# A change to a kernel

A Trainium2 kernel in Tile. Each change is traced through the code before it is run; then its result is given, and at the end why.

## The inputs

From the reference program:

~~~python
D_MODEL = 1024
BATCH = 1
SEQ = 1024
DEPTH = 2
EPS = 1e-6
ROPE_THETA = 10000.0
MASK_VALUE = -1e30
DN_HEADS = 4
DN_DK = 128
DN_DV = 128
DN_CONV = 4
DN_CHUNK = 64
SC_CHANNELS = 512
SC_CONV = 3
HG_HEADS = 4
HG_DK = 128
HG_DV = 128
HG_CHUNK = 64
SWA_PATTERNS = ((128, 1), (512, 4), (2048, 16))
SWA_HEADS = 4
SWA_DH = 128
FFN_HIDDEN = -(-8 * D_MODEL // (3 * 256)) * 256
DN_W = DN_HEADS * DN_DK
DN_VW = DN_HEADS * DN_DV
AB_SPLITS = (2 * DN_W + DN_VW, DN_VW, DN_HEADS, DN_HEADS, SC_CHANNELS, SC_CHANNELS, SC_CHANNELS)
AB_IN = sum(AB_SPLITS)
AB_OUT = DN_VW + SC_CHANNELS
HG_W = HG_HEADS * HG_DK
HG_VW = HG_HEADS * HG_DV
SWA_W = len(SWA_PATTERNS) * SWA_HEADS * SWA_DH
CD_SPLITS = (HG_W, HG_W, HG_VW, HG_VW, SWA_W, SWA_W, SWA_W)
CD_IN = sum(CD_SPLITS)
CD_OUT = HG_VW + SWA_HEADS * SWA_DH
N_EVEN = (DEPTH + 1) // 2
N_ODD = DEPTH // 2
kernel_name = 'hybrid_deltanet_shortconv_hgrn2_dilated_swa'
_drawn_inputs = setup_inputs
def setup_inputs(seed: int = 0) -> dict:
    key = jax.random.key(seed)
    keys = iter(jax.random.split(key, 24))
    f32 = jnp.float32
    def dense(shape, fan_in):
        return jax.random.normal(next(keys), shape, f32) * (fan_in ** -0.5)
    def gain(shape):
        return 1.0 + 0.02 * jax.random.normal(next(keys), shape, f32)
    x = jax.random.normal(next(keys), (BATCH, SEQ, D_MODEL), f32)
    norm_mix_g = gain((DEPTH, D_MODEL))
    norm_ffn_g = gain((DEPTH, D_MODEL))
    norm_final_g = gain((D_MODEL,))
    ab_w_in = dense((N_EVEN, D_MODEL, AB_IN), D_MODEL)
    dn_conv_w = dense((N_EVEN, DN_CONV, 2 * DN_W + DN_VW), DN_CONV)
    dn_a_log = jnp.log(jax.random.uniform(next(keys), (N_EVEN, DN_HEADS), f32, 1.0, 16.0))
    dt = jnp.exp(jax.random.uniform(next(keys), (N_EVEN, DN_HEADS), f32, math.log(1e-3), math.log(1e-1)))
    dn_dt_bias = dt + jnp.log(-jnp.expm1(-dt))
    dn_norm_g = gain((N_EVEN, DN_DV))
    sc_conv_w = dense((N_EVEN, SC_CONV, SC_CHANNELS), SC_CONV)
    ab_w_out = dense((N_EVEN, AB_OUT, D_MODEL), AB_OUT)
    cd_w_in = dense((N_ODD, D_MODEL, CD_IN), D_MODEL)
    hg_lower_bounds = 0.1 * jax.random.normal(next(keys), (N_ODD, HG_W), f32)
    hg_norm_g = gain((N_ODD, HG_DV))
    cd_w_out = dense((N_ODD, CD_OUT, D_MODEL), CD_OUT)
    ffn_w_gate = dense((DEPTH, D_MODEL, FFN_HIDDEN), D_MODEL)
    ffn_w_up = dense((DEPTH, D_MODEL, FFN_HIDDEN), D_MODEL)
    ffn_w_down = dense((DEPTH, FFN_HIDDEN, D_MODEL), FFN_HIDDEN)
    return {'x': x, 'norm_mix_g': norm_mix_g, 'norm_ffn_g': norm_ffn_g, 'norm_final_g': norm_final_g,
            'ab_w_in': ab_w_in, 'dn_conv_w': dn_conv_w, 'dn_a_log': dn_a_log, 'dn_dt_bias': dn_dt_bias,
            'dn_norm_g': dn_norm_g, 'sc_conv_w': sc_conv_w, 'ab_w_out': ab_w_out,
            'cd_w_in': cd_w_in, 'hg_lower_bounds': hg_lower_bounds, 'hg_norm_g': hg_norm_g,
            'cd_w_out': cd_w_out, 'ffn_w_gate': ffn_w_gate, 'ffn_w_up': ffn_w_up, 'ffn_w_down': ffn_w_down}
def setup_inputs(seed=0):
    import zlib
    import numpy as np
    out = dict(_drawn_inputs(seed))
    spreads = {}
    factors = {'norm_ffn_g': 3.262, 'norm_final_g': 2.998, 'dn_norm_g': 7.178, 'hg_norm_g': 8.0}
    for name, (base, spread) in spreads.items():
        noise = np.random.default_rng([zlib.crc32(name.encode()), seed]).standard_normal(out[name].shape)
        drawn = base * np.exp(spread * noise) if base else spread * noise
        out[name] = jnp.asarray(drawn.astype(out[name].dtype))
    for name, factor in factors.items():
        out[name] = (out[name] * factor).astype(out[name].dtype)
    return out
~~~

## The kernel

This version passes the check below. Parts that the changes do not touch are left out, as marked.

~~~python
from contextlib import ExitStack
import numpy as np
import concourse.bass as bass
import concourse.tile as tile
from concourse import mybir
from concourse._compat import with_exitstack
F32 = mybir.dt.float32
F32R = mybir.dt.float32r
I32 = mybir.dt.int32
AF = mybir.ActivationFunctionType
ALU = mybir.AluOpType
PSUM = bass.MemoryType.PSUM
DRAM = bass.MemoryType.DRAM
MULT, ADD, SUB, MAX, MIN = ALU.mult, ALU.add, ALU.subtract, ALU.max, ALU.min
P = 128
T_LEN = 1024
DM = 1024
KT = DM // P
NH = 2
HT = 512
# ... lines 21 to 23 left out
NF = 22
KH = KT // 2
ND = 4 * (NF // 2) * P
SB = 256
PAIRS = [(None, h) for h in range(4)] + [(p, h) for p in (1, 2, 0) for h in range(4)]
VSETS = (8, 10, 44, 46)
# ... lines 30 to 37 left out
    for layer in range(2):
        n += [("g", layer, f) for f in range(NF)] + [("u", layer, f) for f in range(NF)]
    return {k: i for i, k in enumerate(n)}
W_AT = weight_chunks()
@with_exitstack
def hybrid_trunk_kernel(ctx: ExitStack, tc: tile.TileContext, x_t, w_all, w_down, w_ba, vecs, c_f, c_i, c_rope, out):
    nc = tc.nc
    V, S, G, T = nc.vector, nc.scalar, nc.gpsimd, nc.tensor
    dma = nc.sync.dma_start
    def pool(name, side="left", space=None):
        kw = {} if space is None else {"space": space}
        if space is None:
            kw["side"] = side
        if space is not DRAM:
            kw["reuse_waits"] = "tile"
        return tc.tile_pool(name=name, bufs=1, **kw)
    hnp = ctx.enter_context(pool("hnp"))
    ring = ctx.enter_context(pool("ring", side="right"))
# ... lines 56 to 73 left out
    def psu():
        return ps.tile([P, HT], F32, tag="u", name="psu", bufs=3)
    def psm():
        return ps.tile([P, HT], F32, tag="m", name="psm", bufs=3)
    def split(hi, lo, src, eng=V):
        S.copy(hi, src)
        eng.tensor_tensor(lo, src, hi.bitcast(F32), op=SUB)
    def unit():
        return ring.tile([P, 2, DM], F32R, tag="w", name="w", bufs=4)
# ... lines 83 to 86 left out
            raw = ring.tile([P, DM], F32, tag="raw", name="raw", bufs=2)
# ... lines 88 to 94 left out
    def mm3(o, terms, first=True, last=True, late=False, **kw):
# ... lines 96 to 109 left out
    def proj(w, hn, order=range(KT), o=None, first=True, last=True, late=False):
        o = psu() if o is None else o
        mm3(o, [(w[0][:, k, :], w[1][:, k, :], hk(hn, 0, k), hk(hn, 1, k)) for k in order], first, last, late)
        return o
    def quarter(pool_=None, name="hn"):
        p, n = (hnp, 8) if pool_ is None else (pool_, 6)
        return tuple(p.tile([P, KH, HT], F32R, tag="hn", name=name + "hl"[z], bufs=n) for z in range(2))
# ... lines 117 to 119 left out
    vsum = dr.tile([4, 2, P, DM], F32, name="vsum")
    class Trunk:
# ... lines 122 to 129 left out
        def begin(self, half, src, ds=range(KT)):
# ... lines 131 to 136 left out
        def at(self, half, d):
            return self.h[half][d // KH][:, d % KH, :]
        def piece(self, half, d, eng=None, cols=ALL, n=None, alone=True):
# ... lines 140 to 153 left out
        def sums(self, half, cols=ALL, ahead=0):
# ... lines 155 to 177 left out
        def rms(self, half, cols=ALL, ahead=0):
# ... lines 179 to 198 left out
        def scale(self, half, row, pb, ks=range(KT)):
# ... lines 200 to 202 left out
        def norm(self, half, row, dg=None):
            pb = self.spread(self.rms(half) if dg is None else dg)
            hn = [quarter(), quarter()]
# ... lines 206 to 209 left out
    def splits(q, src, ks=((0, 2), (2, 4)), eng=V):
# ... lines 211 to 220 left out
    class Up:
        def __init__(self, layer, left):
# ... lines 223 to 225 left out
            self.sums_d = dr.tile([4, P, ND], F32, name=f"sd{layer}")
# ... lines 227 to 233 left out
        def raw(self, kind, f, spare=False):
            t = self.left.tile([P, DM], F32, tag="spare", name="raw", bufs=1) if spare else \
                ring.tile([P, DM], F32, tag="raw", name="raw", bufs=2)
# ... lines 237 to 242 left out
        def part(self, f, src, left, right, later=None, u=None):
# ... lines 244 to 261 left out
        def sums_late(self, a, b, s):
            G.tensor_tensor(b[:, :HT], a[:, :HT], b[:, :HT], op=SUB)
            G.tensor_tensor(a[:, HT:], a[:, HT:], s[:, :HT], op=SUB)
# ... lines 265 to 272 left out
        def prod(self, o, f, name, b, first=True, last=True, ks=range(KH), late=False):
            w = self.units[f][name]
            mm3(o, [(w[0][:, k, :], w[1][:, k, :], b[0][:, k, :], b[1][:, k, :]) for k in ks], first, last, late,
                skip_group_check=True)
        def p1(self, f, b, late=False):
            self.x[f] = psu()
            self.prod(self.x[f], f, "a11", b, late=late)
# ... lines 280 to 282 left out
        def snap(self, f):
            g = self.g1[f] = self.gate()
            S.copy(g, self.x[f])
# ... lines 286 to 294 left out
        def p5(self, f, t1, z):
            self.z[f] = z
            self.prod(z, f, "s1", t1, late=f == 2)
        def kept(self, left, name):
            if left:
                return self.scratch(name)
            return self.right.tile([P, HT], F32, tag="kr", name=name, bufs=2)
        def p6(self, f, t2):
            self.prod(self.x[f], f, "s2", t2, first=False)
            s = self.u2[f] = self.kept(f < 3, "u2")
            S.copy(s, self.x[f])
        def p7(self, f, t3):
            self.prod(self.x[f], f, "s3", t3, first=False)
        def add22(self, f):
            c = self.c22[f] = self.kept(f >= 3, "c22")
            S.copy(c, self.x[f])
            V.tensor_tensor(c, c, self.z[f], op=ADD)
        def hidden(self):
            return self.right.tile([P, HT], F32, tag="hid", name="hid", bufs=4)
        def end21(self, f, t4):
            x = self.x.pop(f)
            self.prod(x, f, "a22", t4, first=False)
            h = self.first.pop() if self.first else self.hidden()
            V.tensor_tensor(h, self.g1.pop(f), x, op=MULT)
            dma(self.hid[0, f], h)
            self.tiles[f] = [h]
        def end12(self, f, b22):
            z = self.z.pop(f)
            self.prod(z, f, "s4", b22, first=False)
            del self.units[f]
            h = self.hidden()
            V.tensor_tensor(h, self.u2.pop(f), z, op=ADD)
            S.activation(h, h, AF.Silu)
            G.tensor_tensor(h, h, self.c22.pop(f), op=MULT)
            self.late.append(lambda: dma(self.hid[1, f], h))
            self.tiles[f].append(h)
        def end(self, f, t4, b22):
            self.end21(f, t4)
            self.end12(f, b22)
            self.late.pop()()
# ... lines 335 to 340 left out
        def combine(self, f):
            g = f - NF // 2
            if g < 0:
                h0, h1 = self.tiles.pop(f)
                V.tensor_tensor(h0, h1, h0, op=SUB)
                dma(self.ts[0, f], h0)
                return
            (h0, h1), (t2, t3) = self.tiles.pop(f), self.mid.pop(f)
            V.tensor_tensor(t2, h1, t2, op=SUB)
            V.tensor_tensor(t3, h1, t3, op=SUB)
            V.tensor_tensor(h0, h0, t2, op=SUB)
# ... lines 352 to 379 stand in the diff
            self.part(f, src, left, right, todo.append, u)
            return todo[0]
        def run(self, tr, row, b11, b21, hx, close, left, right):
            E = mybir.EngineType
            with tc.manual_schedule(engines={E.PE, E.DVE, E.Activation, E.Pool}):
                b22, t3, t4 = self.turn(tr, row, b11, b21, hx, close, left, right)
            t1, t2 = self.t12
            with tc.manual_schedule(engines={E.PE, E.DVE, E.Activation, E.Pool, E.SP}):
                self.p7(2, t3)
                for f in range(3, NF - 1):
                    self.pair(f, b11, b21, b22, t1, t2, t3, t4)
                self.last_pair(b11, b21, b22, t1, t2, t3, t4, hx)
# ... lines 392 to 398 stand in the diff
            if f == 3:
                a, b, s = self.w3
                self.sums_late(a, b, s)
                self.combine(0)
                self.part_b(3, s)
# ... lines 404 to 418 left out
            if f > 3:
                self.block_load()
            s = self.sums(an, bn)
            self.end21(f - 1, t4)
# ... lines 423 to 435 stand in the diff
            self.part_c(n, bn)
            self.a = an
            self.p7(f, t3)
        def last_pair(self, b11, b21, b22, t1, t2, t3, t4, hx):
            f = NF - 1
            raws = []
            def spare():
                return self.left.tile([P, DM], F32, tag="spare", name="raw", bufs=1)
            def other():
                return self.left.tile([P, DM], F32, tag="s", name="raw", bufs=1)
            def turn():
                return ring.tile([P, DM], F32, tag="raw", name="raw", bufs=2)
# ... lines 448 to 451 left out
            def operand(p=None):
                raw, n = raws.pop(0)
                q = (p or hnp).tile([P, KH, HT], F32R, tag="hn", name="hidq", bufs=6 if p else 8)
                split(q[:, 0:n, :], q[:, 2:2 + n, :], raw)
                self.lead.append(q)
            def ask_w(raw):
                i = len(self.lead_w) * DM
                dma(raw, w_down[self.layer][0, 0][:, i:i + DM])
                self.lead_w.append(raw)
            def weight(i):
                u = unit()
                split(u[:, 0, :], u[:, 1, :], self.lead_w[i])
                self.lead_w[i] = u
            self.p1(f, b11)
            ask(0, spare())
            ask(1, other())
            self.add22(f - 1)
# ... lines 469 to 476 left out
            ask_w(spare())
            self.add11(f, g)
            self.gate11(f)
            self.end21(f - 1, t4)
# ... lines 481 to 484 left out
            self.end12(f - 1, b22)
            operand()
            ask_w(turn())
            self.late.pop()()
# ... lines 489 to 491 left out
            ask_w(spare())
# ... lines 493 to 496 left out
            self.add22(f)
# ... lines 498 to 501 left out
            x = self.bank = psu()
            for k in range(NF // 2):
                w, b = self.lead_w[k // 8], self.lead[k // 2]
                c = slice(k % 8 * P, k % 8 * P + P)
                mm3(x, [(w[:, 0, c], w[:, 1, c], b[:, k % 2, :], b[:, 2 + k % 2, :])], k == 0, k == NF // 2 - 1,
                    skip_group_check=True)
            self.end(f, t4, b22)
        def turn(self, tr, row, b11, b21, hx, close, left, right):
            def sub(eng, dst, x, y):
                eng.tensor_tensor(dst, x, y, op=SUB)
            xa = hx.tile([P, 2, DM], F32, tag="hn", name="xa", bufs=6)
            xu = hx.tile([P, 2, DM], F32R, tag="hn", name="xu", bufs=6)
            for i, kind in enumerate("gu"):
# ... lines 515 to 517 left out
            u0, g0 = (ring.tile([P, DM], F32, tag="raw", name="raw", bufs=2) for _ in range(2))
# ... lines 519 to 522 left out
            split(xu[:, 0, :], xu[:, 1, :], sa)
# ... lines 524 to 547 left out
            t1, b22 = quarter(name="t1"), quarter(name="b22")
# ... lines 549 to 629 left out
    class Local(Up):
        def __init__(self, left):
# ... lines 632 to 634 left out
            self.b12 = dr.tile([P, KH, HT], F32, name="b12")
# ... lines 636 to 677 left out
        def decay(self, f, step):
# ... lines 679 to 698 left out
            else:
                y, c = self.decays[u][1:]
                if step == 4:
                    V.tensor_tensor(c, c, y, op=SUB)
                elif step == 5:
                    S.activation(y, y, AF.Exp, scale=-1.0)
                elif step == 6:
# ... lines 706 to 713 left out
        def rope(self, f, i, half, src):
            r = (None, 4, 16)[PAIRS[f][0]]
            t = slice(half * HT, (half + 1) * HT)
            sw = self.right.tile([P, HT], F32, tag="sw", name="sw", bufs=2)
            S.copy(sw[0:64], src[64:128])
            S.copy(sw[64:128], src[0:64])
# ... lines 720 to 731 left out
        def copy22(self, f):
            c = self.c22[f] = self.right.tile([P, HT], F32, tag="c", name="c", bufs=2)
            S.copy(c, self.x[f])
        def add22(self, f):
            c = self.c22.pop(f)
            if self.turned(f):
                b = self.c22[f] = psm()
                V.tensor_tensor(b, c, self.z[f], op=ADD)
            else:
                V.tensor_tensor(c, c, self.z[f], op=ADD)
                self.silu2(f, 1, c, c)
        def rope22(self, f):
            if f in self.c22:
                self.rope(f, 1, 1, self.c22.pop(f))
            else:
                self.flush()
# ... lines 748 to 759 left out
        def end21(self, f, t4):
            self.prod(self.x[f], f, "a22", t4, first=False)
# ... lines 762 to 768 left out
        def end12(self, f, b22):
            self.prod(self.z[f], f, "s4", b22, first=False)
            del self.units[f]
# ... lines 772 to 783 left out
        def run(self, tr, row, b11, b21, hx, close, left, right):
            self.early(hx)
            E = mybir.EngineType
            engines = {E.PE, E.DVE, E.Activation, E.Pool}
            with tc.manual_schedule(engines=engines):
                b22, t3, t4 = self.turn(tr, row, b11, b21, hx, close, left, right)
            t1, t2 = self.t12
            with tc.manual_schedule(engines=engines | {E.SP}):
# ... lines 792 to 817 stand in the diff
            split(u[:, 0, :], u[:, 1, :], self.vraw[i])
            self.vu.append(u if i >= 14 else u.rearrange("p z (k e) -> p z k e", k=2))
        def rows(self, last, b11, b21, b22, t1, t2, t3, t4):
            def prod(o, i, q, j, ks=range(KH), first=False, end=False):
                t = slice(j * P, (j + 1) * P)
                mm3(o, [(q[0][:, k, t], q[1][:, k, t], self.vu[i + k // 2][:, 0, k % 2], self.vu[i + k // 2][:, 1, k % 2])
                        for k in ks], first, end, skip_group_check=True)
            def store(i, half, j, tile):
# ... lines 826 to 898 stand in the diff
                    store(3, 1, j, u2[j])
# ... lines 900 to 915 stand in the diff
            self.copy22(f - 1)
            self.decay(f - 1, 2)
            self.decay(f - 1, 3)
            if not last:
# ... lines 920 to 926 stand in the diff
            self.part_b(f, self.s)
            self.sums_late(self.a, self.b, self.s)
            self.p2(f, b21, psm())
            g = self.snap(f)
            self.rope22(f - 1)
            self.decay(f - 1, 5)
            self.decay(f, 0)
            self.end21(f - 1, t4)
# ... lines 935 to 938 left out
            self.end12(f - 1, b22)
            self.p6(f, t2)
            self.rope21(f - 1)
            self.part_d(f, self.a)
# ... lines 943 to 948 stand in the diff
            self.decay(f - 1, 7)
# ... lines 950 to 957 stand in the diff
                self.a, self.b = an, bn
            if f == 3:
                self.bounds()
            self.store()
            self.p7(f, t3)
        def early(self, hx):
            def sub(eng, dst, x, y):
                eng.tensor_tensor(dst, x, y, op=SUB)
            xa = hx.tile([P, 2, DM], F32, tag="hn", name="xa", bufs=6)
            xu = hx.tile([P, 2, DM], F32R, tag="hn", name="xu", bufs=6)
            u0, g0 = (ring.tile([P, DM], F32, tag="raw", name="raw", bufs=2) for _ in range(2))
            dma(g0, self.source("g", 0))
            for i, kind in enumerate("gu"):
# ... lines 971 to 978 left out
            split(xu[:, 0, :], xu[:, 1, :], sa)
# ... lines 980 to 986 left out
        def turn(self, tr, row, b11, b21, hx, close, left, right):
            def sub(eng, dst, x, y):
                eng.tensor_tensor(dst, x, y, op=SUB)
# ... lines 990 to 996 left out
            self.prod(y, 0, "a12", b21, last=False, ks=(0,))
            dg = tr.inverse(*parts)
            lows[1]()
            self.prod(y, 0, "a12", b21, first=False, ks=(1, 2, 3))
            pb = tr.spread(dg)
            tr.scale(1, row, pb, range(KH))
# ... lines 1003 to 1007 left out
            self.snaps = left("snaps")
            (a0, b0), (a1, b1) = tr.h[0], tr.h[1]
            lo, hi = slice(0, 2), slice(2, 4)
            t1, b22 = quarter(name="t1"), quarter(name="b22")
# ... lines 1012 to 1019 left out
            def high(t, src, cs=(lo, hi)):
                for c in cs:
                    S.copy(t[0][:, c, :], src[:, c, :])
# ... lines 1023 to 1027 left out
            s = self.left.tile([P, DM], F32, tag="s", name="ws", bufs=1)
            sub(G, s[:, HT:], ga[:, HT:], sa[:, :HT])
            dma(self.b12, a1)
# ... lines 1031 to 1034 left out
            tr.scale(1, row, pb, range(KH, KT))
# ... lines 1036 to 1045 left out
            high(b22, b1)
# ... lines 1047 to 1101 left out
    def down(layer, up, tr, hx, hr, src, step, after):
# ... lines 1103 to 1108 left out
            raw = ring.tile([P, DM], F32, tag="raw", name="raw", bufs=2)
# ... lines 1110 to 1115 left out
            q = p.tile([P, KH, HT], F32R, tag="hn", name="hidq", bufs=b)
# ... lines 1117 to 1120 left out
        def add(half, d, o, cols=ALL, done=True):
# ... lines 1122 to 1162 left out
        for n, (w_src, _, banks, new, then) in enumerate(products):
            ops[n + 1] = []
            ws = {} if n else dict(enumerate(up.lead_w))
            def at(t):
# ... lines 1167 to 1200 left out
    def out_proj(name, cat_d, tr, src, order, half, hp, ahead=None):
# ... lines 1202 to 1226 left out
        for d0, n in ((0, 4), (4, 2), (6, 2)) if layer and not half else ((0, 2), (2, 2), (4, 2), (6, 2)):
            late = d0 == 4 and w is not None
# ... lines 1229 to 1245 left out
    def mixer_ab(hn, rb, hp, tr, first, later, second, close, wba, steps):
# ... lines 1247 to 1261 left out
        def lead(o, half, carry=None):
# ... lines 1263 to 1269 left out
        sums = psm()
# ... lines 1271 to 1287 left out
        def terms(i, ks, wz, hz, first=False, last=False):
# ... lines 1289 to 1299 left out
        terms(1, ka, 0, 0, first=True)
        terms(1, ka, 0, 1)
        terms(1, ka, 1, 0)
        for ks in (kb[0:2], kb[2:4]):
# ... lines 1304 to 1309 left out
        os3.append(proj(wk(wvz, 0), hn[0], (0, 1), last=False))
        u, raw = later
# ... lines 1312 to 1314 left out
        proj(wk(wvz, 0), hn[0], (2,), os3[2], first=False, last=False)
        r = tr.inverse(*parts)
        proj(wk(wvz, 0), hn[0], (3, 4, 5), os3[2], first=False, last=False)
        pb = tr.spread(r)
        proj(wk(wvz, 0), hn[0], (6, 7), os3[2], first=False)
# ... lines 1320 to 1333 left out
        proj(wk(wqk, 1), hn[1], range(1, KT), early[1, 1], first=False)
# ... lines 1335 to 1337 left out
        with ExitStack() as es:
# ... lines 1339 to 1444 left out
            if True:
                ap_ = ea.enter_context(pool("apool", side="right"))
                def at(tag, shape=(HT,), bufs=2, p=ap_):
# ... lines 1448 to 1520 left out
                def step(u, i):
# ... lines 1522 to 1524 left out
                    elif k == "A" and waiting:
# ... lines 1526 to 1603 left out
            def delta(yd, xd, load_al, load_cx):
# ... lines 1605 to 1744 left out
                def levels(c):
                    fs = [(f, n, i % 2) for i, (f, n) in enumerate(
                        ((level4, c + 1), (level3, c + 2), (level2, c + 3), (level1, c + 4))) if 0 <= n < 8]
                    if fs:
# ... lines 1749 to 1757 left out
                        for _, g in gs:
# ... lines 1759 to 1789 left out
            work, left = small(), [0]
            def tick():
                left[0] -= 1
                if left[0] < 1:
                    left[0] = next(work, 1000)
            with tc.manual_schedule(engines={mybir.EngineType.PE}):
                left[0] = next(work)
                short_conv(tick)
                next(steps)
                for _ in work:
                    pass
    def mixer_cd(hn, hp, qkd, wv):
# ... lines 1802 to 1805 left out
        with ExitStack() as es:
# ... lines 1807 to 1810 left out
            def c4(ap):
                return ap.rearrange("p (c t) -> p c t", c=4)
            wp = es.enter_context(pool("swa", side="right"))
            attn = hl("attn", (4, P))
            G.memset(attn, 0.0)
# ... lines 1816 to 1824 stand in the diff
                    dma(z, qkd[None, h][i, :, half * HT:(half + 1) * HT])
                vt = hl("vt", (4, P), 2)
                dma(vt, scr_v[3, half * HT:(half + 1) * HT, h * P:(h + 1) * P].rearrange("(c p) d -> p c d", p=P))
                raws[h, half].append(vt)
            def hgrn(h, half, states):
# ... lines 1830 to 1834 left out
                def decayed(bs):
# ... lines 1836 to 1842 left out
                    V.tensor_tensor(mb[:, :, 1, :], bb[:, :, 1, :], ref, op=SUB)
                    if bs > 1:
                        V.tensor_tensor(mb[:, :, 0, :], ref, bb[:, :, 0, :], op=SUB)
# ... lines 1846 to 1852 left out
                def blocks(od, a, x):
                    for c in range(4):
                        for r in range(4):
                            z = slice(c * P + r * 32, c * P + (r + 1) * 32)
# ... lines 1857 to 1865 left out
                blocks(od[:, 0:P], kk, q)
                for i, m in enumerate(ms):
                    blocks(od[:, (i + 1) * P:(i + 2) * P], m, m)
# ... lines 1869 to 1875 left out
                for i in range(2):
                    blocks(od[:, i * P:(i + 1) * P], ms[i], ms[i])
# ... lines 1878 to 1890 left out
                for r in (0, 64):
                    for e in range(2):
                        S.copy(attn[r:r + 32, e::2, r + 32:r + 64],
                               od[r + e * 32:r + e * 32 + 32, 2 * P:2 * P + 64].rearrange("p (c t) -> p c t", c=2))
                for r in range(2):
                    S.copy(attn[0:64, r::2, 64:128],
                           od[r * 64:(r + 1) * 64, 3 * P:4 * P].rearrange("p (c t) -> p c t", c=2))
                for r in range(4):
                    z = slice(r * 32, (r + 1) * 32)
# ... lines 1900 to 1906 left out
                V.tensor_tensor(b3, b3[:, :, P - 1:P].to_broadcast([P, 4, P]), b3, op=SUB)
# ... lines 1908 to 1914 left out
                S.copy(kt, c4(o))
# ... lines 1916 to 1958 left out
            def hgrn_gates(tick):
                ws = [wload(("cd", 12 + 2 * i), ("cd", 13 + 2 * i)) for i in range(2)]
                for h in range(4):
                    for half in range(NH):
                        while done_c[0] <= 2 * h + half:
                            next(hg_chain, None)
                        oc = hl("oc")
                        dma(oc, scr_g[half, h])
                        xg = hl("xg", bufs=2)
# ... lines 1968 to 1974 stand in the diff
                def part(o, tt, ks):
                    t = slice(tt % 4 * P, tt % 4 * P + P)
                    mm3(o, [(hk(hn[tt // 4], 0, k)[:, t], hk(hn[tt // 4], 1, k)[:, t], v[k // 2][:, 0, k % 2],
                             v[k // 2][:, 1, k % 2]) for k in ks], ks[0] == 0, ks[-1] == KT - 1)
                def put(tt, o):
                    vs = tl("sw", bufs=2)
                    S.copy(vs, o)
# ... lines 1982 to 1991 stand in the diff
                if (h, p) == (1, 0):
                    with tc.issue_after(gate_store[0]):
                        return swa_qk_now(h, p)
                return swa_qk_now(h, p)
# ... lines 1996 to 2006 left out
            def values(h, p):
                vp = tl("vp", (8, P), 2)
                sv = scr_v[p][:, h * P:(h + 1) * P]
                if p == 0:
                    dma(vp, sv.rearrange("(j i) d -> i j d", i=P))
                elif p == 1:
                    s4 = sv.rearrange("(b i r) d -> i b r d", b=2, r=4)
                    v4 = vp.rearrange("i (r b) d -> i b r d", b=2)
                    for b in range(2):
                        dma(v4[:, b], s4[:, b])
                else:
                    s4 = sv.rearrange("(i j e) d -> e i j d", j=8, e=2)
                    for e in range(2):
                        for b in range(2):
                            r = (e + b) % 2 * 64
                            dma(vp[r:r + 64, b::2], s4[e][:, b::2])
                return vp
            class Attend:
                def __init__(self, h, p, q, k, vp):
                    self.h, self.p, self.q, self.k, self.vp = h, p, q, k, vp
# ... lines 2027 to 2029 left out
                def blocks(self, n):
                    a = 0
                    for j in (2 * n, 2 * n + 1):
                        m = self.tiles[j]
                        yield j, j % 4, m, slice(a, a + m * P)
                        a += m * P
                def scores(self, n):
# ... lines 2037 to 2039 left out
                    for j, jj, m, z in self.blocks(n):
# ... lines 2041 to 2048 left out
                    for j, jj, m, z in self.blocks(n):
# ... lines 2050 to 2054 left out
                def short_scores(self):
# ... lines 2056 to 2064 left out
                    for j in range(8):
                        z = slice(j * 64, (j + 1) * 64)
# ... lines 2067 to 2070 left out
                def short_flip(self, n):
# ... lines 2072 to 2074 left out
                    for i in range(2):
                        pt = self.pt[n + i] = diag[i]
                        copy, z = (V.tensor_copy if i else S.copy), o[:, i * P:(i + 1) * P]
                        with tc.high_priority(offset=200):
                            copy(pt[0:64, 0:256].rearrange("p (a t) -> p a t", t=64)[:, 0::3],
                                 z[0:64].rearrange("p (a t) -> p a t", t=64))
                            copy(pt[64:128, 128:192], z[64:128, 0:64])
# ... lines 2082 to 2181 left out
            late, wanted, heads = [], [], []
# ... lines 2183 to 2185 left out
            def local():
                line = [None, None]
                while True:
                    nxt = None
# ... lines 2190 to 2211 left out
            def tick(cost):
                live = done_c[0] < 8, bool(wanted or heads or busy[0])
                for i in range(2):
                    credit[i] = min(credit[i] + rate[i] * cost, 3.0 if live[i] else 1.0)
                while credit[0] >= 1 and done_c[0] < 8:
                    credit[0] -= 1
                    next(hg_chain, None)
                while credit[1] >= 1 and (wanted or heads or busy[0]):
                    credit[1] -= 1
                    next(loc)
# ... lines 2222 to 2235 left out
    mes = ExitStack()
    hp = mes.enter_context(pool("mix"))
    HALVES = slice(0, HT), slice(HT, DM)
    w0, w1 = ((unit(), ring.tile([P, DM], F32, tag="raw", name="raw", bufs=2)) for _ in range(2))
# ... lines 2240 to 2247 left out
    hn = [[quarter(), quarter()] for _ in range(NH)]
# ... lines 2249 to 2252 left out
        S.activation(hi, x, AF.Copy, scale=g)
        V.scalar_tensor_tensor(lo, x, g, hi.bitcast(F32), op0=MULT, op1=SUB)
    def second(step, ds=None, r=[]):
# ... lines 2256 to 2260 left out
        elif step == 2:
            r.append(tr.sums(1))
        elif step == 3:
            r.append(tr.inverse(*r.pop()))
        else:
            S.copy(rb[1], tr.spread(r.pop()))
    def coming(name):
        u, raw = unit(), ring.tile([P, DM], F32, tag="raw", name="raw", bufs=2)
        dma(raw, w_all[W_AT[name]])
        return u, raw
    def arrived(u, raw):
        split(u[:, 0, :], u[:, 1, :], raw)
# ... lines 2273 to 2278 left out
    ordered.enter_context(tc.manual_schedule(engines={E.PE, E.DVE, E.Activation}))
# ... lines 2280 to 2286 left out
    tr.load(0, x_t[0], range(4, KT))
    dma(cf[:, 0:P], c_f[:, 0:P])
    wraw, wba = hp.tile([P, KT, 8], F32, name="wba_raw"), hp.tile([P, KT, 32], F32, name="wba")
    dma(wraw, w_ba)
    G.memset(wba, 0.0)
    def half_arrived(w, c):
        u, raw = w
        split(u[:, 0, c], u[:, 1, c], raw[:, c])
# ... lines 2295 to 2299 left out
    first = [[w0[0], w1[0]], []]
# ... lines 2301 to 2303 left out
    ring.tile([P, 24], F32, name="pad")
# ... lines 2305 to 2307 left out
    for d in range(5, KT):
# ... lines 2309 to 2311 left out
    V.tensor_tensor(wba[:, :, 0:8], wraw, vec[:, R_MIX:R_MIX + KT, None].to_broadcast([P, KT, 8]), op=MULT)
    squares(0, range(3, KT))
    later = w1
    residual = x_t
    def finish(half, dg):
        pb = tr.spread(dg)
        for k in range(KT):
            tr.scale(half, R_FIN, pb, (k,))
            if k % 2:
                dma(out[half, k - 1:k + 1].rearrange("k p t -> p k t"), tr.h[half][k // KH][:, k % KH - 1:k % KH + 1, :])
    def gain(half, d, cols=ALL):
        h = tr.at(half, d)[:, cols]
        S.activation(h, h, AF.Copy, scale=vec[:, R_FIN + d:R_FIN + d + 1])
    def scaled(half, cols, pb, ks=((0, 2), (2, 4), (4, 6), (6, 8))):
        for a, b in ks:
            h = tr.h[half][a // KH][:, a % KH:a % KH + b - a, cols]
            V.tensor_tensor(h, h, pb[:, None, :].to_broadcast([P, b - a, pb.shape[1]]), op=MULT)
            dma(out[half, a:b, :, cols].rearrange("k p t -> p k t"), h)
    for layer in range(2):
        if layer == 0:
            ahead = [None]
            begun = out_proj("abo", cat[0][0], None, x_t[0], (4, 5, 6, 7, 0, 1, 2, 3), 0, hp, ahead)
            mixer_ab(hn, rb, hp, tr, first, later, second, es.close, wba, begun)
        else:
            with ExitStack() as fes:
                loc = Local(fes.enter_context(pool("sums")))
                b1 = hn[0]
                h1, wf = loc.run(tr, R_MIX + KT, *b1, hx, es.close, lambda n: fes.enter_context(pool(n)),
                                 lambda n: fes.enter_context(pool(n, side="right")))
            hes.close()
            mes = ExitStack()
            hp = mes.enter_context(pool("mix"))
            mixer_cd([b1, h1], hp, loc.qk, wf)
        es = ExitStack()
        tr = Trunk(es)
        row = R_FFN + layer * KT
        if layer == 0:
            ahead[0] = tr
        for half in range(NH):
# ... lines 2351 to 2356 stand in the diff
                    dg = tr.inverse(*parts)
                if half == 1 and d == 3:
                    b1 = norm_first(tr, row, dg)
        mes.close()
        hes = ExitStack()
        with ExitStack() as fes:
            hx = hes.enter_context(pool("hx"))
            up = Up(layer, fes.enter_context(pool("sums")))
            up.run(tr, row, *b1, hx, es.close, lambda n: fes.enter_context(pool(n)),
                   lambda n: fes.enter_context(pool(n, side="right")))
        es = ExitStack()
        nxt = []
        with ExitStack() as fes:
            tr = Trunk(es)
            hr = fes.enter_context(pool("hr"))
            for half in range(NH):
                tr.begin(half, None, ())
            def after(half, d, cols):
                with tc.high_priority(offset=100):
                    tr.piece(half, d, cols=cols, n=(d + half * KH) % KT, alone=half == 1)
                if layer == 0:
                    tr.save(half, d, hd[1][half])
                elif half == 1:
                    gain(half, d, cols)
            def step(q, sums=None):
                if q == 0:
                    nxt.append(tr.inverse(*sums))
                if q == 1:
                    if layer == 0:
                        nxt.append(tr.norm(0, R_MIX + KT, nxt.pop()))
                    else:
                        finish(0, nxt.pop())
            down(layer, up, tr, hx, hr, hd[2 * layer], step, after)
        hn, residual = nxt, hd[1]
    hes.close()
    es.close()
def shape_constants():
# ... lines 2394 to 2406 left out
    for n, b in enumerate(LV_SMALL):
# ... lines 2408 to 2415 left out
def laid_out(i):
    def cols(w, n):
        return w.reshape(KT, P, n, P).transpose(2, 1, 0, 3).reshape(n, P, DM)
    ab, cd = i["ab_w_in"][0], i["cd_w_in"][0]
    cd = cols(cd, 52)
    for n, m in VGROUPS:
        cd[n:n + m] = cd[n:n + m].reshape(m, P, m, KT // m, P).transpose(2, 1, 3, 0, 4).reshape(m, P, DM)
    blocks = [cols(ab[:, :2048], 16), cols(ab[:, 2056:], 12), cols(i["ab_w_out"][0], 8),
              cd, cols(i["cd_w_out"][0], 8)]
    for layer in range(2):
        blocks += [cols(i["ffn_w_gate"][layer], NF), cols(i["ffn_w_up"][layer], NF)]
    w_all = np.concatenate(blocks, axis=0)
    down = i["ffn_w_down"]
    w_down = np.ascontiguousarray(down.reshape(2, 2, NF // 2, P, 2, 4, P).transpose(0, 4, 1, 3, 5, 2, 6)).reshape(
        2, 2, 2, P, ND)
    x_t = np.ascontiguousarray(i["x"][0].reshape(NH, HT, KT, P).transpose(0, 3, 2, 1))
    w_ba = np.ascontiguousarray(ab[:, 2048:2056].reshape(KT, P, 8).transpose(1, 0, 2))
# ... lines 2433 to 2437 left out
    return [x_t, w_all, w_down, w_ba, np.ascontiguousarray(vecs)] + shape_constants()
def kernel(**inputs):
# ... lines 2440 to 2444 left out
    for i, a in enumerate(laid_out({k: np.asarray(v) for k, v in inputs.items()})):
# ... lines 2446 to 2453 left out
~~~

## The check

Each version is built for the chip and then run in the instruction-level simulator with its race detector on. The run must end, and the outputs must be finite and agree with the reference within bounds. A version can fail by a data race, a semaphore race, a deadlock, NaN or inf, wrong values, a read of memory that it has not written, or a refusal by the build. The simulator fills memory that was never written with NaN and refuses most reads of bytes that still belong to an earlier tile. Tile gives a tile its slot at its first write; tiles of one tag take their slots in the order in which the code first writes them, while other ready work may be reordered; a deadlock over slots is found when the kernel is built.

## Change 1, to the kernel above

~~~diff
--- before.py
+++ after.py
@@ -352,28 +352,20 @@
             for i, x in enumerate((t2, t3, h0)):
                 dma(self.ts[i + 1, g], x)
         def block_load(self):
-            n = self.blocks - ND // SB
-            if n < (0 if self.layer else 2 * DM // SB):
+            if self.blocks < ND // SB:
+                c = slice(self.blocks * SB, (self.blocks + 1) * SB)
                 a = self.right.tile([P, 4, SB], F32, tag="sd", name="sd", bufs=1)
-                if n < 0:
-                    c = slice(self.blocks * SB, (self.blocks + 1) * SB)
-                    dma(a, w_down[self.layer].rearrange("x y p n -> p (x y) n")[:, :, c])
-                    d = self.sums_d.rearrange("s p n -> p s n")[:, :, c]
-                else:
-                    i, c = n // (DM // SB), slice(n % (DM // SB) * SB, (n % (DM // SB) + 1) * SB)
-                    for j, at in enumerate(VSETS):
-                        dma(a[:, j], w_all[W_AT["cd", at + i]][:, c])
-                    d = vsum[:, i].rearrange("s p n -> p s n")[:, :, c]
-                self.block = d, a
+                dma(a, w_down[self.layer].rearrange("x y p n -> p (x y) n")[:, :, c])
+                self.block = c, a
                 self.blocks += 1
         def block_sums(self):
             if self.block:
-                d, a = self.block
+                c, a = self.block
                 V.tensor_tensor(a[:, 3], a[:, 2], a[:, 3], op=ADD)
                 V.tensor_tensor(a[:, 2], a[:, 0], a[:, 2], op=SUB)
                 V.tensor_tensor(a[:, 0], a[:, 3], a[:, 0], op=SUB)
                 V.tensor_tensor(a[:, 1], a[:, 1], a[:, 0], op=SUB)
-                dma(d, a)
+                dma(self.sums_d.rearrange("s p n -> p s n")[:, :, c], a)
                 self.block = None
         def prepared(self, f, src, left, right, u=None):
             todo = []
@@ -392,7 +384,6 @@
             self.combine(NF - 1)
         def pair(self, f, b11, b21, b22, t1, t2, t3, t4):
             n = f + 1
-            more = (5, 7, 9, 11) if self.layer else range(4, 16)
             self.p1(f, b11)
             self.add22(f - 1)
             an = self.raw("g", n, n % 3 == 1)
@@ -423,13 +414,13 @@
             self.part_a(n, an)
             self.sums_late(an, bn, s)
             self.end12(f - 1, b22)
-            if f in more:
+            if f in (5, 7, 9, 11):
                 self.block_sums()
             self.late.pop()()
             if f - 1 >= NF // 2:
                 self.ask(f - 1)
             self.p6(f, t2)
-            if f in more:
+            if f in (5, 7, 9, 11):
                 self.block_load()
             self.p5(f, t1, psg())
             self.part_b(n, s)
@@ -792,26 +783,18 @@
                 last = len(PAIRS) - 1
                 for f in range(3, last + 1):
                     self.pair(f, f == last, b11, b21, b22, t1, t2, t3, t4)
-                self.copy22(last)
-                self.add22(last)
-                self.end21(last, t4)
-                self.rope22(last)
-                self.v_unit()
-                self.end12(last, b22)
                 self.rows(last, b11, b21, b22, t1, t2, t3, t4)
             return [t1, b22], self.vu[14:]
+        def v_raw(self):
+            i = len(self.vraw) % 4
+            raw = ring.tile([P, DM], F32, tag="raw", name="raw", bufs=2) if i in (1, 2) else \
+                self.left.tile([P, DM], F32, tag=("spare", None, None, "s")[i], name="raw", bufs=1)
+            self.vraw.append(raw)
+            return raw
         def v_ask(self):
-            i = len(self.vraw)
-            if i < 14:
-                name, k = ("cd", 8), i % 2
-                blk = (8, 10, 0, 2, 3, 1, 46)[i // 2]
-                src = w_all[W_AT["cd", blk + k]] if blk >= 8 else vsum[blk, k]
-            elif i < 16:
-                src = w_all[W_AT["cd", 48 + i - 14]]
-            raw = self.left.tile([P, DM], F32, tag="spare", name="raw", bufs=1) if i % 3 == 0 else \
-                ring.tile([P, DM], F32, tag="raw", name="raw", bufs=2)
-            dma(raw, src)
-            self.vraw.append(raw)
+            i, k = len(self.vraw), len(self.vraw) % 2
+            blk = (8, 10, 0, 2, 3, 1, 46, 48)[i // 2]
+            dma(self.v_raw(), w_all[W_AT["cd", blk + k]] if blk >= 8 else vsum[blk, k])
         def v_unit(self):
             i = len(self.vu)
             u = unit()
@@ -826,73 +809,70 @@
                 dma(scr_v[i, half * HT + j * P:half * HT + (j + 1) * P, :], tile)
             def zt():
                 return self.right.tile([P, HT], F32, tag="z", name="z", bufs=3)
+            def nxt():
+                self.v_unit()
+                self.v_ask()
+            def back(n):
+                dma(self.v_raw().rearrange("p (k t) -> p k t", k=2), self.b12[:, 2 * n:2 * n + 2, :])
             x = [psu(), psu()]
+            self.copy22(last)
+            self.add22(last)
             for j in range(2):
                 prod(x[j], 0, b11, j, first=True)
+            self.end21(last, t4)
+            self.rope22(last)
+            self.end12(last, b22)
             self.rope21(last)
             self.add12(last)
-            self.v_ask()
-            self.v_unit()
+            nxt()
             self.rope12(last)
-            self.v_ask()
             x += [psu(), psg()]
             for j in range(2, 4):
                 prod(x[j], 0, b11, j, first=True)
-            self.v_unit()
+            nxt()
             while self.adds or self.stores:
                 self.flush()
-            self.v_ask()
             g, y = [], []
             for j in range(4):
                 y.append(psm())
                 prod(y[j], 2, b21, j, first=True, end=True)
                 g.append(zt())
                 S.copy(g[j], x[j])
-                if j > 1:
-                    self.v_unit()
-                    self.v_ask()
                 V.tensor_tensor(g[j], g[j], y[j], op=ADD)
                 store(3, 0, j, g[j])
+                if j > 1:
+                    nxt()
             u2 = []
             for n in range(2):
                 for j in range(4):
                     prod(x[j], 4, t2, j, range(2 * n, 2 * n + 2))
                 if n == 0:
-                    self.v_unit()
-                    self.v_ask()
+                    nxt()
             for j in range(4):
                 u2.append(self.scratch("u2"))
                 S.copy(u2[j], x[j])
-            self.v_unit()
-            self.v_ask()
+            nxt()
             for n in range(2):
                 for j in range(4):
                     prod(x[j], 6, t3, j, range(2 * n, 2 * n + 2))
-                self.v_unit()
-                self.v_ask()
-            def late(j):
-                c = self.right.tile([P, HT], F32, tag="c", name="c", bufs=2)
-                S.copy(c, x[j])
-                return c
+                nxt()
+                if n == 1:
+                    nxt()
             for a in (0, 2):
                 z = []
                 for j in (a, a + 1):
                     z.append(psm())
                     prod(z[-1], 8, t1, j, first=True)
-                    c = late(j)
+                    c = self.right.tile([P, HT], F32, tag="c", name="c", bufs=2)
+                    S.copy(c, x[j])
+                    if j == 0:
+                        nxt()
                     V.tensor_tensor(c, c, z[-1], op=ADD)
                     store(1, 1, j, c)
-                if a == 0:
+                if a:
+                    nxt()
                     self.v_unit()
-                    self.v_unit()
-                    self.v_ask()
-                    self.v_ask()
-                else:
-                    self.v_unit()
-                    self.v_unit()
-                    back = [ring.tile([P, DM], F32, tag="raw", name="raw", bufs=2) for _ in range(2)]
-                    for i, raw in enumerate(back):
-                        dma(raw.rearrange("p (k t) -> p k t", k=2), self.b12[:, 2 * i:2 * i + 2, :])
+                    back(0)
                 for i, j in enumerate((a, a + 1)):
                     prod(z[i], 10, b22, j, end=True)
                     V.tensor_tensor(u2[j], u2[j], z[i], op=ADD)
@@ -900,16 +880,15 @@
             for j in range(4):
                 prod(x[j], 12, t4, j, end=True)
                 if j < 2:
-                    c = slice(2 * j, 2 * j + 2)
-                    split(t1[0][:, c, :], t1[1][:, c, :], back[j].rearrange("p (k t) -> p k t", k=2))
-                if j == 1:
-                    self.v_ask()
-                    self.v_ask()
+                    self.v_unit()
+                    if j == 0:
+                        back(1)
                 c = zt()
                 S.copy(c, x[j])
                 store(1, 0, j, c)
-                if j > 1:
-                    self.v_unit()
+            for n in range(2):
+                c = slice(2 * n, 2 * n + 2)
+                split(t1[0][:, c, :], t1[1][:, c, :], self.vraw[16 + n].rearrange("p (k t) -> p k t", k=2))
         def pair(self, f, last, b11, b21, b22, t1, t2, t3, t4):
             n = f + 1
             self.p1(f, b11, True)
@@ -920,7 +899,6 @@
                 an = self.raw("g", n, n % 3 == 1)
             else:
                 self.vraw, self.vu = [], []
-                self.v_ask()
                 self.v_ask()
             self.add22(f - 1)
             self.decay(f - 1, 4)
@@ -943,6 +921,9 @@
             self.decay(f - 1, 6)
             if not last:
                 bn = self.raw("u", n, n % 3 == 2)
+            else:
+                self.v_ask()
+                self.v_ask()
             self.add12(f - 1)
             if not last:
                 self.part_a(n, an)
@@ -950,8 +931,9 @@
             self.store()
             self.p5(f, t1, psg())
             if last:
-                self.v_unit()
-                self.v_ask()
+                for _ in range(2):
+                    self.v_unit()
+                    self.v_ask()
             self.rope12(f - 1)
             if not last:
                 self.s = self.sums(an, bn)
@@ -1816,9 +1798,12 @@
             st, carry = hl("st", (3, P)), hl("carry", (P,))
             raws = {}
             def halves_of(w, half, tick):
-                o = proj(w, hn[half], range(KH), last=False)
-                tick(0.5)
-                return proj(w, hn[half], range(KH, KT), o, first=False)
+                o = psu()
+                for k in range(0, KT, 2):
+                    if k:
+                        tick(0.25)
+                    proj(w, hn[half], range(k, k + 2), o, first=k == 0, last=k == KT - 2)
+                return o
             def hgrn_fq(h, half):
                 raws[h, half] = [hl(n, bufs=2) for n in ("b", "kk", "q")]
                 for i, z in zip((2, 3, 1), raws[h, half]):
@@ -1968,7 +1953,7 @@
                         S.activation(xg, halves_of(wk(ws[h // 2], h % 2), half, tick), AF.Tanh, scale=0.5)
                         V.scalar_tensor_tensor(xg, xg, 1.0, oc, op0=ADD, op1=MULT)
                         gate_store[0] = dma(catd[half][h], xg).ins
-                        tick(0.5)
+                        tick(0.25)
             def swa_v(p, tick, w=()):
                 w = [*w, *wload(*(("cd", 40 + p * 4 + i) for i in range(len(w), 4)))]
                 v = [u.rearrange("p z (k e) -> p z k e", k=2) for u in w]
@@ -1982,10 +1967,10 @@
                     dma(scr_v[p, tt * P:(tt + 1) * P, :], vs)
                 for tts in ((0, 1, 2), (3,), (4,), (5, 6, 7)):
                     os_ = [psu() for _ in tts]
-                    for ks in ((range(0, 2), range(2, 4), range(4, 6), range(6, 8)) if len(tts) > 1 else (range(KT),)):
+                    for ks in (range(0, 2), range(2, 4), range(4, 6), range(6, 8)):
                         for tt, o in zip(tts, os_):
                             part(o, tt, ks)
-                        tick(0.75 if len(tts) > 1 else 1)
+                            tick(0.25)
                     for tt, o in zip(tts, os_):
                         put(tt, o)
             def swa_qk(h, p):
@@ -2351,6 +2336,24 @@
             steps = begun if half + layer == 0 else out_proj(("abo", "cdo")[layer], cat[layer][half], tr, residual[half],
                              ((4, 5, 6, 7, 0, 1, 2, 3), (0, 1, 2, 4, 5, 6, 3, 7))[layer], half, hp)
             for d, _ in enumerate(steps):
+                if layer + half == 0:
+                    if d in (0, 1):
+                        if d == 0:
+                            vp = mes.enter_context(pool("vsums"))
+                            sets = []
+                        sets.append([vp.tile([P, DM], F32, name="vs") for _ in VSETS])
+                        for t, at in zip(sets[d], VSETS):
+                            dma(t, w_all[W_AT["cd", at + d]])
+                    if d in (2, 3, 4, 5):
+                        t = sets[d // 2 - 1]
+                        if d % 2 == 0:
+                            G.tensor_tensor(t[3], t[2], t[3], op=ADD)
+                            V.tensor_tensor(t[2], t[0], t[2], op=SUB)
+                            G.tensor_tensor(t[0], t[3], t[0], op=SUB)
+                        else:
+                            G.tensor_tensor(t[1], t[1], t[0], op=SUB)
+                            for i in range(4):
+                                dma(vsum[i, d // 2 - 1], t[i])
                 if half == 1 and d == 1:
                     parts = tr.sums(0, ahead=60)
                 if half == 1 and d == 2:
~~~

### Trace

1. The hunks, in order.
 - `block_load`/`block_sums`: only the `ND // SB` blocks of `sums_d` remain; the `vsum` branch goes. Tag "sd", one slot.
 - `Up.pair`: the extra blocks run at f in (5, 7, 9, 11) for both layers.
 - `Local.run`: the tail of the last pair moves into `rows`; `v_raw` cycles spare, ring raw, ring raw, "s".
 - `rows` and `pair`: `v_unit`, `v_ask` and `back` are regrouped; tags "w" (4 slots), "raw" (2), "spare" (1), "s" (1), "u" and "m" PSUM.
 - `halves_of`, `hgrn_gates`, `swa_v`: smaller `tick` portions, those in `halves_of` inside an open accumulation group.
 - Main loop: a pool "vsums" in `mes`, eight tiles named "vs", and the arithmetic that writes `vsum`.

2. Does `sums_d` still get all its blocks? `ND // SB` = 5632 / 256 = 22. The printed calls are `if f > 3: self.block_load()` for f = 4..20, 17 loads, and 4 more at (5, 7, 9, 11). That is 21, one short of 22. Layer 1 ran with the same four values and the same bound of 22 blocks, while the old layer 0 had 17 + 12 = 29 for 30. One further load therefore lies in left-out lines for both layers, and layer 0 now counts as layer 1 did.

3. Do the unit and raw counts close? In the last pair: `v_ask` 0, then 1 and 2, then twice unit and ask, giving 2 units and raws 0..4. In `rows`: two `nxt` give 4 and 7; j = 2, 3 give 6 and 9; the n == 0 trip 7 and 10; after u2 8 and 11; the t3 loop 9 and 12, then 11 and 14; a = 0, j = 0 gives 12 and 15; a = 2 gives 13 and 16, then unit 14 and `back(0)` as raw 16; the final loop makes units 15 and 16 with `back(1)` as raw 17. The later `self.vraw[16 + n]` names exactly the two backs.

4. Does any product read a unit not yet made? `prod(..., i, ...)` reads `vu[i]` and `vu[i + 1]`. Bases 0, 2, 4, 6, 8, 10, 12 find 2, 4, 6, 8, 11, 12, 14 units at their first use. Each is there.

5. Can a unit wait for a slot whose reader stands later? With four "w" slots, unit i of the v set replaces unit i - 4. Unit 4 follows all four products of base 0; unit 6 follows those of base 2; unit 8 those of base 4; unit 10 both passes of base 6; unit 12 all of base 8; unit 14 both `a` trips of base 10. Units 0 and 1 come after `p2` and `p5` of the last pair, and units 2 and 3 after `end21` and `end12`. The exact contents of `part_*` are left out, but no printed read of an old v unit follows its replacement.

6. Can raw slots block? Ask i + 3 always follows unit i: ask 3 (tag "s") follows `sums_late` of that pair, ask 4 (spare) follows the split of raw 0, ask 5 (ring) follows units 1 and 2. For 7, 11 and 15 the earlier "s" raws 3, 7 and 11 are already split. Raw 16 replaces spare raw 12 after unit 13; raw 17 takes a ring slot after units 13 and 14. These chains run forward. The early `prod` into x[0] and x[1] needs two "u" banks beside `self.x[last]`, which is three of three. The third new one comes after `rope21(last)`.

7. Are values kept? `blk = (8, 10, 0, 2, 3, 1, 46, 48)[i // 2]` yields 48 and 49 for i = 14, 15, the sources of the old branch. `b12` slices are [P, 2, 512] against a raw of 1024 columns, and `t1` is overwritten after all base 8 products were issued.

8. Do the smaller ticks alter sums? `halves_of` sets first at k = 0 and last at k = 6 of one `psu` bank, four steps of two. Ticks total 0.75 + 0.25 = 1, as before. In `swa_v` three banks may be open during a tick, which the former code also did. Flags and operands are the same.

9. Is the new `vsum` arithmetic right? d = 0 and 1 load `at + d`; d = 2, 3 take `sets[0]`, d = 4, 5 take `sets[1]`. t3 = t2 + t3, t2 = t0 - t2, t0 = t3 - t0, t1 = t1 - t0 match the old block. Pool and VectorE operands are all fp32 in SBUF, which both may access. Whether `begun` still yields six times after the `next(steps)` in `mixer_ab` depends on left-out lines of `out_proj`; no finding there.

10. Where do the eight "vs" tiles live? `pool("vsums")` returns `tc.tile_pool(name=name, bufs=1, **kw)`. The tiles are made by `sets.append([vp.tile([P, DM], F32, name="vs") for _ in VSETS])`, with no `tag` and no `bufs`. A tile without a tag takes its name as tag, so that tiles made in a loop share the pool's slots. Here that is one tag "vs" and one slot of 4 KiB, not eight slots. Elsewhere the printed untagged tiles have distinct names, such as "wba_raw", "wba" and f"sd{layer}"; none shows two live tiles of one untagged name.

11. What happens with one slot? At d = 0 `dma(t, w_all[W_AT["cd", at + d]])` first-writes t0, which takes the slot. The DMA into t1 is the next first write of the tag and needs t0 released. The release of t0 waits for all its accessors, among them `V.tensor_tensor(t[2], t[0], t[2], op=SUB)` at d = 2. That needs t2, which comes after t1 in the same tag and can have no slot until t1 is released. `G.tensor_tensor(t[3], t[2], t[3], op=ADD)` likewise needs t2 and t3 live at once. No reordering helps: the waits form a cycle, t1 on t0, t0's reader on t2, t2 on t1. The second set repeats the pattern.

12. Would space refuse it first? With a shared tag the pool adds only 4 KiB. The contents of "mix", the trunk and the constants are left out, so the total cannot be formed.

13. Weighing: the regrouped v pipeline, its raws and its ticks close on printed lines. The number of yields from `out_proj` stays open. The "vs" tiles are met earlier, and under name-as-tag their cycle holds on every schedule; the remaining doubt is whether an untagged tile with an explicit name has a slot of its own. The forecast is a deadlock over slots found when the kernel is built.

Verdict before the run: it deadlocks (chance of passing: 40 in 100).

### Result

The version deadlocked.

~~~text
DeadlockException: Deadlock detected!
Tile raw_5122 (needed by I-5123, InstDMACopy from kernel.py::237) is waiting for a slot of tag 'spare' of pool 'sums' (bufs=1); all of that tag's slots are held by raw_4679.
Tile vs_4030 (needed by I-4034, InstDMACopy from kernel.py::2346) is waiting for a slot of tag 'vs' (without tag= or offset=, a tile's tag is its name) of pool 'vsums' (bufs=1); all of that tag's slots are held by vs_4029.
Tile raw_4834 (needed by I-4835, InstDMACopy from kernel.py::237) is waiting for a slot of tag 'raw' (without tag= or offset=, a tile's tag is its name) of pool 'ring' (bufs=2); all of that tag's slots are held by raw_4681, raw_4682.
If the tiles on a line above must be live at the same time, raise bufs= for their tag or give some of them another tag.
  line 2452, in kernel: with _tile.TileContext(nc) as tc:
~~~

## Trying a fix

Steps 10 and 11 found it: vs_4030 is t1's tile, needed by its DMA at line 2346, and vs_4029 is t0's, holding the only slot of tag 'vs' in pool 'vsums'. The four tiles of one set must be live together, so the tag needs four slots.

~~~diff
--- before.py
+++ after.py
@@ -2342,5 +2342,5 @@
                             vp = mes.enter_context(pool("vsums"))
                             sets = []
-                        sets.append([vp.tile([P, DM], F32, name="vs") for _ in VSETS])
+                        sets.append([vp.tile([P, DM], F32, name="vs", bufs=4) for _ in VSETS])
                         for t, at in zip(sets[d], VSETS):
                             dma(t, w_all[W_AT["cd", at + d]])
~~~

Four slots hold one set. The second set's loads wait only for the first set's arithmetic and stores, at d = 2 and 3, and these need nothing of the second set. The two raw lines are likely followers of the ordered VectorE work stuck behind `t[2]`. The pool grows from 4 to 16 KiB, against 32 for eight slots; the space total and the count of yields rest on left-out lines. Chance of passing: 77 in 100.

The patched version passed the check.

The run confirms that four slots in the tag let the build end and the values agree; the patched version was not run on a chip. The patch cures the fault. It gives up an overlap: each load of the second set waits until a tile of the first is free, which with the stores at d = 3 orders more than eight slots would. The two raw waits, called likely followers from left-out lines, vanished with it.

## Why change 1 failed

The deciding rule comes from the message: without `tag=` or `offset=`, a tile's tag is its name. One `name=` in a comprehension therefore puts every tile that it makes on the same slots, and bufs=1 leaves one. Before the change the four parts of a sum lay in one tile, `a = self.right.tile([P, 4, SB], F32, tag="sd", name="sd", bufs=1)`, so that a single slot held them all.

On a chip. The build stops while the instructions are being ordered, so no program exists and nothing reaches a chip.

The trace in hindsight. The forecast was right, and steps 10 and 11 decided it. Step 13's doubt, whether a named but untagged tile has its own slot, is settled by the message: it has none. The patched version settles step 12's space question for 16 KiB in the pool only. Its pass also bears out the regrouping of steps 3 to 8 and the yields left open in step 9, taken together and not each alone. Step 2 rested on left-out lines for its 22nd load.

To carry over. When a change makes several tiles of one name in a pool, with neither `tag=` nor `offset=`, count how many must be live at once: they share the slots that `bufs=` gives that name, which is one slot where the pool's bufs=1 stands.
